# A change to a kernel

A Trainium2 kernel in raw Bass. Each change is traced through the code before it is run; then its result is given, and at the end why.

## The inputs

From the reference program:

~~~python
D_MODEL = 1024
BATCH = 1
SEQ = 1024
DEPTH = 1
DEC_BATCH = 8
DEC_SEQ = 8
PAST_LEN = 2048
PAGE_SIZE = 128
GLA_HEADS = 4
GLA_DK = 128
GLA_DV = 256
GLA_RANK = 16
GLA_TAU = 16.0
GLA_CHUNK = 64
SWA_HEADS = 16
SWA_KV_HEADS = 2
SWA_GROUP = SWA_HEADS // SWA_KV_HEADS
SWA_HEAD_DIM = 64
WINDOW = 128
SWA_BLOCK = WINDOW
PEER_HEADS = 8
PEER_NKEYS = 128
PEER_N_EXPERTS = PEER_NKEYS * PEER_NKEYS
PEER_QDIM = 256
PEER_HALF = PEER_QDIM // 2
PEER_TOPK = 16
PEER_BLOCK = 256
EPS = 1e-6
GLA_QK = GLA_HEADS * GLA_DK
GLA_V = GLA_HEADS * GLA_DV
SWA_Q = SWA_HEADS * SWA_HEAD_DIM
SWA_KV = SWA_KV_HEADS * SWA_HEAD_DIM
IN_SIZES = (GLA_QK, GLA_QK, GLA_V, GLA_V, GLA_RANK, SWA_Q, SWA_KV, SWA_KV, D_MODEL, D_MODEL)
IN_WIDTH = sum(IN_SIZES)
kernel_name = "gla_swa_sink_peer_hybrid_step"
_drawn_inputs = setup_inputs
def setup_inputs(seed: int = 0) -> dict:
    key = jax.random.key(seed)
    ks = jax.random.split(key, 24)
    f32 = jnp.float32
    nrm = lambda k, shp, s: jax.random.normal(k, shp, f32) * s
    win_buf = min(WINDOW, PAST_LEN)
    return {
        "x_prompt": nrm(ks[0], (BATCH, SEQ, D_MODEL), 1.0),
        "x_sample": nrm(ks[1], (DEC_BATCH, DEC_SEQ, D_MODEL), 1.0),
        "cache_win_k": nrm(ks[2], (DEPTH, DEC_BATCH, win_buf, SWA_KV_HEADS, SWA_HEAD_DIM), 1.0),
        "cache_win_v": nrm(ks[3], (DEPTH, DEC_BATCH, win_buf, SWA_KV_HEADS, SWA_HEAD_DIM), 1.0),
        "state_gla": nrm(ks[4], (DEPTH, DEC_BATCH, GLA_HEADS, GLA_DK, GLA_DV), 1.0),
        "norm_mix": 1.0 + nrm(ks[5], (DEPTH, D_MODEL), 0.02),
        "w_in": nrm(ks[6], (DEPTH, D_MODEL, IN_WIDTH), D_MODEL ** -0.5),
        "gla_w_decay": nrm(ks[7], (DEPTH, GLA_RANK, GLA_QK), GLA_RANK ** -0.5),
        "gla_b_decay": nrm(ks[8], (DEPTH, GLA_QK), 0.1),
        "gla_norm": 1.0 + nrm(ks[9], (DEPTH, GLA_DV), 0.02),
        "swa_sinks": nrm(ks[10], (DEPTH, SWA_HEADS), 0.5),
        "w_branch_a": nrm(ks[11], (DEPTH, GLA_V, D_MODEL), GLA_V ** -0.5),
        "w_branch_b": nrm(ks[12], (DEPTH, SWA_Q, D_MODEL), SWA_Q ** -0.5),
        "w_out": nrm(ks[13], (DEPTH, D_MODEL, D_MODEL), D_MODEL ** -0.5),
        "norm_ffn": 1.0 + nrm(ks[14], (DEPTH, D_MODEL), 0.02),
        "peer_w_q": nrm(ks[15], (DEPTH, D_MODEL, PEER_HEADS * PEER_QDIM), D_MODEL ** -0.5),
        "peer_keys1": nrm(ks[16], (DEPTH, PEER_HEADS, PEER_NKEYS, PEER_HALF), PEER_HALF ** -0.5),
        "peer_keys2": nrm(ks[17], (DEPTH, PEER_HEADS, PEER_NKEYS, PEER_HALF), PEER_HALF ** -0.5),
        "peer_u": nrm(ks[18], (DEPTH, PEER_N_EXPERTS, D_MODEL), D_MODEL ** -0.5),
        "peer_v": nrm(ks[19], (DEPTH, PEER_N_EXPERTS, D_MODEL), PEER_HEADS ** -0.5),
        "norm_final": 1.0 + nrm(ks[20], (D_MODEL,), 0.02),
    }
def setup_inputs(seed=0):
    import zlib
    import numpy as np
    out = dict(_drawn_inputs(seed))
    spreads = {}
    factors = {'gla_norm': 3.549, 'swa_sinks': 8.0, 'norm_final': 8.688, 'norm_ffn': 3.212}
    for name, (base, spread) in spreads.items():
        noise = np.random.default_rng([zlib.crc32(name.encode()), seed]).standard_normal(out[name].shape)
        drawn = base * np.exp(spread * noise) if base else spread * noise
        out[name] = __import__('jax').numpy.asarray(drawn.astype(out[name].dtype))
    for name, factor in factors.items():
        out[name] = (out[name] * factor).astype(out[name].dtype)
    return out
~~~

## The kernel

This version passes the check below. Parts that the changes do not touch are left out, as marked.

~~~python
from contextlib import ExitStack
import concourse.bass as bass
from concourse import mybir
F32 = mybir.dt.float32
F32R = mybir.dt.float32r
U32 = mybir.dt.uint32
ALU = mybir.AluOpType
ACT = mybir.ActivationFunctionType
AX_X = mybir.AxisListType.X
P = 128
D = 1024
KT = D // P
SEQ = 1024
SEQS = 8
STEPS = 8
NSAMP = SEQS * STEPS
TOK = SEQ + NSAMP
TILES = SEQ // P
BANK = 512
# ... lines 20 to 23 left out
SWA_HEADS, KV_HEADS, HD, WINDOW = 16, 2, 64, 128
GROUP = SWA_HEADS // KV_HEADS
MASKED = -1e30
HEADS, NKEYS, HALF, TOPK = 8, 128, 128, 16
# ... lines 28 to 30 left out
def wait(eng, sem, value):
    if not isinstance(value, int) or value > 0:
        eng.wait_ge(sem, value)
# ... lines 34 to 51 left out
WIDTH = 2 * P
SMALL = RANK + 2 * KV_HEADS * HD
KV = KV_HEADS * HD
LAST = TILES
# ... lines 56 to 58 left out
TOKEN_KINDS = {"v": 0, "gg": D}
FEATURE_KINDS = {"gq": 0, "gk": 4, "sq": 8, "ga": 16, "gb": 24}
CHUNKS = 1 + len(KINDS)
BLOCK = 3 * P
class Span:
    def __init__(self, first, count, before, base, stretch):
        self.first, self.count = first, count
        self.n = count * P
        self.blocks = self.n // BLOCK
        self.index = before.index + 1 if before else 0
# ... lines 69 to 91 left out
    def at(self, x):
        return self.base + self.stretch * x
# ... lines 94 to 101 left out
def merged(*streams):
    waiting = []
    for n, stream in enumerate(streams):
        place = next(stream, None)
        if place is not None:
            waiting.append((place, n, stream))
    while waiting:
        first = min(waiting, key=lambda item: item[:2])
        waiting.remove(first)
        place = next(first[2], None)
        if place is not None:
            waiting.append((max(place, first[0]), first[1], first[2]))
GROUP_TILES = 3
# ... lines 115 to 128 stand in the diff
KEYS = WINDOW + STEPS
PER_BANK = BANK // KEYS
QUAD = P // 32
LANE = 8
def layer_stage(nc, sem, i_, o_, z_tok, z_feat, z_kv, z_kT, z_b, oa_rows, ob_cols, h_rows, xn_rows, scores, d_xT):
    QSCALE = DK ** -0.5
    U_RING, V_RING = 7, 7
    RING = 3
    BR_PIECES, WO_PIECES, WQ_PIECES = KT, D // WIDTH, HEADS
    PIECES = BR_PIECES + WO_PIECES + WQ_PIECES
    x_dram, u_dram, v_dram, y_dram = i_("x"), i_("u"), i_("v"), o_["y"]
    with ExitStack() as ctx:
        def sb(name, shape, dt=F32):
            return ctx.enter_context(nc.sbuf_tensor(name, shape, dt))
# ... lines 143 to 145 left out
        iota = sb("iota", [P, P])
        iota16 = iota[:, 0:TOPK]
        keep = sb("keep", [P, 2, P])
        S = sb("S", [P, GLA_HEADS, DV])
# ... lines 150 to 155 left out
        def project_room(tag, n):
            def fill(r, sb):
# ... lines 158 to 165 left out
                late = sb(tag + "late", [P, max(3 * n, 2 * D)])
# ... lines 167 to 210 left out
        d_slot = sb("d_slot", [P, 3, DN])
# ... lines 212 to 280 left out
            r.xn = sb("f_xn", [P, 2, D])
            r.g_ffn = sb("f_g_ffn", [P, D])
            r.keys = sb("f_keys", [P, 2 * HEADS, NKEYS])
            r.q_sb = sb("f_q_sb", [P, 2, BLOCK])
            r.s_sb = sb("f_s_sb", [P, 2, GROUP_TILES, 2 * NKEYS])
            r.stat = sb("f_stat", [P, GROUP_TILES, 4])
# ... lines 287 to 292 stand in the diff
        W = shared(dense_fill)
# ... lines 294 to 301 stand in the diff
        O = pb("O", [P, D])
        U = pb("U", [P, BANK])
        o_ps = pb("e_o_ps", [P, D])
        tr_bank = pb("e_tr", [P, BANK])
        tr = tr_bank[:, 0:2 * P].rearrange("p (s n) -> p s n", s=2)
        d_tr = tr_bank[:, 2 * P:3 * P]
        d_ps = U[:, 0:DN]
        d_built_ps = U[:, :].rearrange("p (t j) -> p t j", t=BATCH)
# ... lines 310 to 317 left out
        made = sem("made")
# ... lines 319 to 396 left out
        f_turn_taken = sem("f_turn_taken")
# ... lines 398 to 410 left out
        expT_ready = sem("e_expT_ready")
# ... lines 412 to 415 left out
        w_turned = sem("e_w_turned")
        wT_ready = sem("e_wT_ready")
# ... lines 418 to 432 left out
        d_turned = sem("d_turned")
        d_turn_taken = sem("d_turn_taken")
        d_x_stored = sem("d_x_stored")
        d_u_in = [sem(f"d_u_in{s}") for s in range(D_RING)]
        d_v_in = [sem(f"d_v_in{s}") for s in range(D_RING)]
        d_oi_ready = sem("d_oi_ready")
        d_x_in, x_in_0 = f_consts, 32 * FEEDS
        d_abs, abs_0 = f_turn_taken, 4 * (LAST + 1)
        d_wj_ready, wj_ready_0 = br_taken, 2 * KT * FEEDS
        d_built, built_0 = f_s_done, 2 * HEADS * FEEDS
        d_a_taken, a_taken_0 = f_s_taken, 2 * HEADS * FEEDS
        d_g_done, g_done_0 = q_done, 2 * HEADS * FEEDS
        d_act_ready, act_ready_0 = q_ready, 2 * HEADS * FEEDS
        d_h_ready, h_ready_0 = merge_ready, KT * FEEDS
        d_o_done, o_done_0 = wo_done, WO_PIECES * (LAST + 1)
# ... lines 448 to 461 left out
        def size(g):
            return len(FEED_TILES[g])
# ... lines 464 to 472 left out
        def norm_at(g, i):
            return wo_at(g, WO_PIECES - 1, i) + 8.0
# ... lines 475 to 498 left out
        def feed(g, x):
            base, stretch = feed_at[g]
            return base + stretch * x
# ... lines 502 to 507 left out
        def scored(g, h):
            return feed(g, q_at(g, h, 1) + wide(g) + 6.0) + 0.5
        start = scored(0, 1) + 26.0
        gaps = []
        def pitch(p):
            return [us for first, us in PITCH if p >= first][-1]
        def at_slot(p):
            us = sum((min(p, until) - first) * us for (first, us), (until, _) in zip(PITCH, PITCH[1:] + ((1e9, 0.0),)) if p > first)
            return start + us + sum(extra for first, extra in gaps if p >= first)
        def tile_of(p):
# ... lines 518 to 530 stand in the diff
            if p < END:
                return at_slot((p * HEADS + h) * TOPK + k)
            if p == END:
                return at_slot(END * P + (h * (TOPK // 2) + k) * 1.5)
            return at_slot(END * P + P * 0.75 + (h * TOPK + k) * 0.5)
        def v_at(p, i):
            if p < END - 1:
                return at_slot((p + 1) * P + i)
            if p == END - 1:
                return at_slot(END * P + 0.75 * i)
            return at_slot(END * P + P * 0.75 + 0.5 * i)
        def slots(p):
            return TOPK // 2 if p == END else TOPK
        def tokens(p):
            return NSAMP if p == END else P
        def done_at(p):
            return v_at(p, tokens(p) - 1) + 2.0 * pitch(p * P)
# ... lines 548 to 556 stand in the diff
        low_items = [span.item0 + n for span in spans for n in span.low_items()]
        def stores_before(item):
            return sum(1 for n in range(item % 3, item, 3) if n not in low_items)
        def ps_of(g):
            return early_ps if g.index == 0 else late_ps
        def chunk_view(buffer, c):
            width = SMALL if c == 0 else WIDTH
            return buffer[:, 0:KT * width].rearrange("p (k n) -> p k n", k=KT)
        def quarter(buffer, c, part):
# ... lines 566 to 568 left out
        def project_rows(sp, g, r):
# ... lines 570 to 572 left out
            sp.dma_start(r.g_mix[:, :], i_("g_mix").to_broadcast([P, D])).then_inc(j_consts, 16)
# ... lines 574 to 593 left out
        def project_out(sp, g, r):
# ... lines 595 to 608 left out
            for b in range(g.blocks):
                yield out_at(n)
                col = g.first * P + b * BLOCK
# ... lines 612 to 614 left out
            for c, kind in enumerate(KINDS):
                nth = c - KINDS.index(kind)
                if kind in TOKEN_KINDS:
                    col = TOKEN_KINDS[kind] + nth * WIDTH
# ... lines 619 to 623 left out
                else:
                    for half in range(2):
                        for b in range(g.blocks):
                            yield out_at(n)
                            col = g.first * P + b * BLOCK
# ... lines 629 to 632 left out
        def project_decay_out(sp, g, r):
            for j in range(GLA_HEADS):
                yield decay_at(g, j) + 9.0 * g.blocks * g.stretch
                sp.wait_ge(b_ready, GLA_HEADS * g.index + j + 1)
                sp.dma_start(z_b[j, :, g.first * P:g.first * P + g.n], r.la).then_inc(b_stored, 16)
# ... lines 638 to 640 left out
        def after_project(sp, g):
            after_items(sp, g, g.items)
            sp.wait_ge(b_stored, 16 * GLA_HEADS * (g.index + 1))
# ... lines 644 to 656 left out
        def project_turn_act(act, g, r):
            for i in range(g.count):
                n = g.tiles0 + i
                for c in range(2):
                    yield turn_at(g, i) + 0.8 + 0.8 * c
                    act.wait_ge(j_turned, 2 * n + c + 1)
                    act.activation(r.xh[:, 4 * c:4 * c + 4, i * P:(i + 1) * P], t_ps[c], ACT.Copy).then_inc(xh_ready, 1)
# ... lines 664 to 1229 left out
        def sample_act(act):
# ... lines 1231 to 1252 left out
            for seq in range(SEQS):
                yield sample(111.5 + 3.0 * seq)
                col = (seq % 2) * BANK
# ... lines 1256 to 1261 left out
        def sample_dve(dve, chain):
# ... lines 1263 to 1286 left out
            for h in range(GLA_HEADS):
# ... lines 1288 to 1304 left out
                for seq in range(SEQS):
# ... lines 1306 to 1309 left out
                    dve.scalar_tensor_tensor(out=r.st[:, h % 2, seq, :], in0=r.st[:, h % 2, seq, :],
                                             scalar=r.last_e[:, h % 2, seq:seq + 1], in1=state_place(seq),
                                             op0=ALU.mult, op1=ALU.add).then_inc(S_ready, 1)
# ... lines 1313 to 1326 left out
            dve.tensor_tensor(r.m[:, 2, :], r.sink[:, :].to_broadcast([P, SEQS]), r.m[:, 0, :], ALU.subtract).then_inc(neg_ready, 1)
# ... lines 1328 to 1331 left out
            dve.tensor_tensor(r.s[:, :, :], r.s[:, :, :], r.m[:, 3, :].unsqueeze(2).to_broadcast([P, SEQS, KEYS]),
                              ALU.mult).then_inc(p_ready, 1)
        def sample_pe(pe):
# ... lines 1335 to 1370 left out
            def turn(seq):
                col = (seq % 2) * BANK
# ... lines 1373 to 1375 left out
                pe.transpose(X[0:STEPS, col + P:col + 2 * P], r.s[:, seq, WINDOW:KEYS], ident[:, :]).then_inc(pT_ps, 1)
# ... lines 1377 to 1398 left out
        def tiles_by(g):
            return FEED_TILES[g][-1] + 1
        def first_tile(g):
            return FEED_TILES[g][0]
# ... lines 1403 to 1407 left out
            sp.wait_ge(oa_stored, 16 * done)
            sp.wait_ge(ob_stored, 16 * done)
            if extra:
                sp.wait_ge(n_st_out, 16 * GLA_HEADS)
        def after_feed(sp, g):
            for s in range(2):
# ... lines 1414 to 1421 stand in the diff
            if g == 0:
                after_items(sp, early, early.items)
            for i, t in enumerate(feed_tiles(g)):
                if i == 2:
                    yield feed(g, oa_at(g, 0) + 2.0)
                    sp.wait_ge(f_turned, 2 * (turns_before(g) + 1))
                sp.dma_start(F.xn[:, i % 2, :], oa_rows[t]).then_inc(oa_in[i % 2], 16)
            for i, t in enumerate(feed_tiles(g)):
                sp.dma_start(F.obT[:, :, i * P:(i + 1) * P], ob_cols[t].rearrange("p (k n) -> p k n", k=KT)).then_inc(ob_in, 16)
            sp.dma_start(F.g_ffn[:, :], i_("g_ffn").to_broadcast([P, D])).then_inc(f_consts, 16)
            sp.dma_start(F.keys[:, :, :], i_("keys")).then_inc(f_consts, 16)
# ... lines 1433 to 1446 left out
        def feed_rows(sp, g):
            yield feed(g, br_at(g, KT) + 0.5)
            sp.wait_ge(br_done, 2 * KT * (g + 1))
            for i, t in enumerate(feed_tiles(g)):
                sp.dma_start(F.hs[:, i, :], x_dram[t * P:(t + 1) * P, :]).then_inc(rows_in[i], 16)
        def feed_pieces(sp, g):
            for j in range(PIECES):
# ... lines 1454 to 1457 left out
                wait(sp, piece_used, q - RING + 1)
                sp.dma_start(F.ring[:, q % RING, :], i_("w_feed")[j]).then_inc(piece_in[q % RING], 16)
        def feed_rows_out(sp, g):
            for i, t in enumerate(feed_tiles(g)):
                yield feed(g, norm_at(g, i) + 7.0)
                n = first_tile(g) + i
# ... lines 1464 to 1474 stand in the diff
                sp.wait_ge(f_s_taken, 2 * (HEADS * g + h + 1))
                rows = scores[first_tile(g):tiles_by(g), :, h * 2 * NKEYS:(h + 1) * 2 * NKEYS]
                sp.dma_start(rows.rearrange("t p n -> p t n"), F.s_sb[:, h % 2, 0:size(g), :]).then_inc(s_stored[h % 2], 16)
        def feed_turn_act(act, g):
            for what in range(2):
                for i in range(size(g)):
                    n = turns_before(g) + size(g) * what + i
                    for c in range(2):
                        yield feed(g, (norm_at(g, i) + 8.0 if what else oa_at(g, i) + 1.2) + 1.2 * c)
                        act.wait_ge(f_turned, 2 * n + c + 1)
                        act.activation((F.xnT if what else F.oaT)[:, 4 * c:4 * c + 4, i * P:(i + 1) * P],
                                       q_ps[c].rearrange("p (k n) -> p k n", k=4), ACT.Copy).then_inc(f_turn_taken, 1)
        def feed_norm_act(act, g):
            for i in range(size(g)):
                n = first_tile(g) + i
                yield feed(g, norm_at(g, i))
                act.wait_ge(h_ready, WO_PIECES * first_tile(g) + size(g) * (WO_PIECES - 1) + i + 1)
                act.wait_ge(f_turned, 2 * (turns_before(g) + size(g) + max(i - 1, 0)))
                wait(act, f_xn_stored[n % 2], 16 * (n // 2))
                act.activation(F.xn[:, n % 2, :], F.hs[:, i, :], ACT.Square, accum_out=F.stat[:, i, 0:1]).then_inc(f_sq, 1)
                yield feed(g, norm_at(g, i) + 2.5)
                act.wait_ge(f_rt_in, n + 1)
                act.activation(F.stat[:, i, 2:3], F.stat[:, i, 1:2], ACT.Sqrt).then_inc(f_rt, 1)
        def feed_query_act(act, g):
            for h in range(HEADS):
                for half in range(2):
# ... lines 1501 to 1504 left out
                    act.activation(F.q_sb[:, half, 0:size(g) * P], q_ps[half][:, 0:size(g) * P], ACT.Copy).then_inc(q_ready, 1)
        def feed_score_act(act, g):
            for h in range(HEADS):
                for half in range(2):
# ... lines 1509 to 1513 left out
                    act.activation(F.s_sb[:, h % 2, 0:size(g), half * NKEYS:(half + 1) * NKEYS], s_ps[:, 0:size(g), :], ACT.Copy).then_inc(f_s_taken, 1)
        def feed_merge(dve, chain, g):
            for j in range(KT):
# ... lines 1517 to 1520 left out
                dve.tensor_tensor(F.mT[:, j, 0:w], w_ps[0][:, 0:w], F.gates[:, j % 2, 0, 0:w], ALU.mult).then_inc(br_taken, 1)
                yield feed(g, br_at(g, j) + 2 * wide(g) + 0.5)
                dve.wait_ge(br_done, 2 * n + 2)
                dve.tensor_tensor(F.gates[:, j % 2, 1, 0:w], w_ps[1][:, 0:w], F.gates[:, j % 2, 1, 0:w], ALU.mult).then_inc(br_taken, 1)
                yield feed(g, br_at(g, j) + 2 * wide(g) + 1.0)
                dve.wait_ge(br_taken, 2 * n + 2)
                dve.tensor_tensor(F.mT[:, j, 0:w], F.mT[:, j, 0:w], F.gates[:, j % 2, 1, 0:w], ALU.add).then_inc(merge_ready, 1)
        def feed_residual(dve, g):
            for c in range(WO_PIECES):
                for i in range(size(g)):
# ... lines 1531 to 1533 left out
                    if c == 0:
                        dve.wait_ge(rows_in[i], 16 * sum(size(n) > i for n in range(g + 1)))
                    cols = slice(c * WIDTH, (c + 1) * WIDTH)
                    dve.tensor_tensor(F.hs[:, i, cols], F.hs[:, i, cols], w_ps[item % 2][:, 0:WIDTH], ALU.add).then_inc(h_ready, 1)
        def feed_norm_dve(dve, chain, g):
            for i in range(size(g)):
# ... lines 1540 to 1542 left out
                dve.tensor_scalar(F.stat[:, i, 1:2], F.stat[:, i, 0:1], 1.0 / D, EPS, ALU.mult, ALU.add).then_inc(f_rt_in, 1)
# ... lines 1544 to 1548 left out
                dve.scalar_tensor_tensor(out=F.xn[:, n % 2, :], in0=F.hs[:, i, :], scalar=F.stat[:, i, 3:4],
                                         in1=F.g_ffn[:, :], op0=ALU.mult, op1=ALU.mult).then_inc(f_xn_ready, 1)
        def feed_turn(pe, g):
            for what in range(2):
                for i in range(size(g)):
# ... lines 1554 to 1561 left out
                    for c in range(2):
                        wait(pe, f_turn_taken, 2 * (n - 1) + c + 1)
# ... lines 1564 to 1567 left out
        def feed_branches(pe, g):
            for j in range(KT):
                q, n = PIECES * g + j, KT * g + j
                for b in range(2):
# ... lines 1572 to 1574 left out
                    if j == 0 and b == 0:
                        pe.wait_ge(f_turn_taken, 2 * (turns_before(g) + size(g)))
                    elif j == 0:
                        pe.wait_ge(ob_in, 16 * tiles_by(g))
# ... lines 1579 to 1603 left out
        def feed_queries(pe, g):
            for h in range(HEADS):
                q = PIECES * g + BR_PIECES + WO_PIECES + h
                for half in range(2):
# ... lines 1608 to 1611 left out
                    pe.wait_ge(f_turn_taken, 4 * tiles_by(g))
# ... lines 1613 to 1620 left out
        def feed_scores(pe, g):
            for h in range(HEADS):
                for half in range(2):
# ... lines 1624 to 1628 left out
                    wait(pe, f_s_taken, n)
                    for i in range(size(g)):
                        last = pe.matmul(s_ps[:, i, :], F.q_sb[:, half, i * P:(i + 1) * P], F.keys[:, 2 * h + half, :],
                                         start=True, stop=True)
                    last.then_inc(f_s_done, 1)
        def unit_at(u):
# ... lines 1635 to 1658 stand in the diff
        position = {tile_of(p): p for p in range(END + 1)}
        def picked_by(n):
            dense = sum(t in DENSE for t, h in pick_order[:n])
            return n - dense, dense
        def score_loads(sp):
            for q in range(len(pick_order) // 2):
                t, h = pick_order[2 * q]
                g = feed_of(t)
# ... lines 1667 to 1674 left out
        def expert_rows(sp):
            for p in range(END + 1):
# ... lines 1677 to 1679 left out
                for s in range(2):
                    sp.wait_ge(f_xn_stored[s], 16 * ((tiles_by(g) + 1 - s) // 2))
                wait(sp, u_used, P * (p - 1))
                sp.dma_start(xn[:, p % 2, :], xn_rows[t * P:(t + 1) * P, :]).then_inc(xn_in[p % 2], 16)
                if p == 0:
                    sp.dma_start(g_final[:, :], i_("g_final").to_broadcast([P, D])).then_inc(consts, 16)
        def expert_out(sp):
            for p in range(END + 1):
                n, t = tokens(p), tile_of(p)
                yield v_at(p, 40)
                sp.wait_ge(h_stored, 16 * tiles_by(feed_of(t)))
# ... lines 1691 to 1695 left out
        def dense_rows(sp):
            yield dense_at - 2.0
            after_feed(sp, FEEDS - 1)
            sp.wait_ge(out_copied, 16 * 7)
            sp.dma_start(W.xT[:, :, :], d_xT).then_inc(d_x_in, 16)
            yield step_at(2 * WIN - 30)
            sp.wait_ge(d_h_ready, h_ready_0 + 2 * WIN - 48)
            rows = h_rows[DENSE[0] * P:DENSE[0] * P + DN, :].rearrange("(i p) d -> p i d", p=P)
            sp.dma_start(d_h[:, :, :], rows).then_inc(d_hy_in, 16)
            for i, t in enumerate(DENSE):
                yield dense_end + 16.0 + 6.0 * i
                sp.wait_ge(d_y_ready, y_ready_0 + i + 1)
                sp.dma_start(y_dram[t * P:(t + 1) * P, :], d_y[:, i, :]).then_inc(d_y_stored, 16)
        def dense_weights(sp):
            for s in range(2 * WIN):
                yield dense_at + 1.0 + s if s < D_RING else step_at(s - D_RING) + STEP_US - 2.0
                if s == 0:
                    sp.wait_ge(d_x_in, x_in_0 + 16)
                wait(sp, d_g_done, g_done_0 + s - D_RING + 1)
                sp.dma_start(W.u[:, s % D_RING, :], i_("u_dense")[s]).then_inc(d_u_in[s % D_RING], 16)
                yield dense_at + 1.5 + s if s < D_RING else step_at(s - D_RING) + 2 * STEP_US
                wait(sp, d_o_done, o_done_0 + s - D_RING + 1)
# ... lines 1718 to 1725 stand in the diff
                dve.wait_ge(d_picked, HEADS * (i + 1))
                dve.tensor_tensor(d_gate[:, :, :], d_best[:, :, :], d_best[:, :, 0:1].to_broadcast([P, HEADS, TOPK]),
                                  ALU.subtract).then_inc(d_gate_in, 1)
                yield dense_turn_at(i) + 3.0
                dve.wait_ge(d_gate_exp, i + 1)
                chain.link(dve.tensor_reduce(d_sum[:, :], d_gate[:, :, :], AX_X, ALU.add))
                chain.link(dve.reciprocal(d_sum[:, :], d_sum[:, :]))
                dve.tensor_tensor(d_gate[:, :, :], d_gate[:, :, :], d_sum[:, :].unsqueeze(2).to_broadcast([P, HEADS, TOPK]),
                                  ALU.mult).then_inc(d_w_ready, 1)
        def dense_turn(pe):
            for i in range(len(DENSE)):
                for what in range(3):
                    yield dense_turn_at(i) + 0.5 + 1.5 * what + (2.0 if what == 2 else 0.0)
                    if what == 2:
                        pe.wait_ge(d_w_ready, i + 1)
                        src = d_gate[:, :, :]
                    else:
                        pe.wait_ge(d_picked, HEADS * (i + 1))
                        src = d_keys[:, what, :, :]
                    wait(pe, d_turn_taken, 3 * i + what)
                    pe.transpose(d_tr[:, :], src.rearrange("p h k -> p (h k)"), ident[:, :]).then_inc(d_turned, 1)
        def dense_turn_act(act):
            for i in range(len(DENSE)):
                for what in range(3):
                    if what == 2:
                        yield dense_turn_at(i) + 1.0
                        act.wait_ge(d_gate_in, i + 1)
# ... lines 1753 to 1791 stand in the diff
                    count = DN * w + n
                    yield build_at(w, n) + 1.5
                    if count == 0:
                        pe.wait_ge(f_s_taken, 2 * HEADS * FEEDS)
                        pe.wait_ge(q_ready, 2 * HEADS * FEEDS)
                        pe.wait_ge(f_turn_taken, 4 * (LAST + 1))
                        pe.wait_ge(h_ready, WO_PIECES * (LAST + 1))
# ... lines 1799 to 1809 stand in the diff
            for s in range(2 * WIN):
                yield step_at(s)
                if s % WIN == 0:
                    pe.wait_ge(d_a_taken, a_taken_0 + DN // BATCH * (s // WIN + 1))
                if s == 0:
                    pe.wait_ge(d_x_in, x_in_0 + 16)
# ... lines 1816 to 1821 left out
        def dense_gelu(act):
            for s in range(2 * WIN):
                yield step_at(s) + 3.8
                act.wait_ge(d_g_done, g_done_0 + s + 1)
                wait(act, d_h_ready, h_ready_0 + s - 1)
                if s % WIN == 0:
                    act.wait_ge(d_built, built_0 + DN * (s // WIN + 1))
                act.activation(d_act[:, s % 2, :], d_ps, ACT.Gelu).then_inc(d_act_ready, 1)
        def dense_scale(dve):
            for s in range(2 * WIN):
                yield step_at(s) + 4.4
                dve.wait_ge(d_act_ready, act_ready_0 + s + 1)
                if s % WIN == 0:
                    dve.wait_ge(d_a_taken, a_taken_0 + DN // BATCH * (s // WIN + 1))
                    dve.wait_ge(d_built, built_0 + DN * (s // WIN + 1))
                wait(dve, d_o_done, o_done_0 + s - 1)
                dve.tensor_tensor(d_H[:, s % 2, :], d_act[:, s % 2, :], W.A[:, s % WIN, :], ALU.mult).then_inc(d_h_ready, 1)
        def dense_sums(pe):
            for s in range(2 * WIN):
                yield step_at(s) + STEP_US + 0.1
                pe.wait_ge(d_h_ready, h_ready_0 + s + 1)
# ... lines 1843 to 1848 left out
                last.then_inc(d_o_done, 1)
        def dense_finish(dve, chain):
            for i in range(len(DENSE)):
                yield dense_end + 2.0 * i
                dve.wait_ge(d_hy_in, hy_in_0 + 16)
                dve.wait_ge(d_o_done, o_done_0 + 2 * WIN)
# ... lines 1855 to 1860 left out
            for i in range(len(DENSE)):
                yield dense_end + 5.0 + 2.0 * i
                dve.wait_ge(d_sq, sq_0 + i + 1)
                dve.tensor_scalar(d_stat[:, i, 1:2], d_stat[:, i, 0:1], 1.0 / D, EPS, ALU.mult, ALU.add).then_inc(d_ms, 1)
            for i in range(len(DENSE)):
# ... lines 1866 to 1869 left out
                dve.scalar_tensor_tensor(out=d_y[:, i, :], in0=d_h[:, i, :], scalar=d_stat[:, i, 3:4],
                                         in1=g_final[:, :], op0=ALU.mult, op1=ALU.mult).then_inc(d_y_ready, 1)
# ... lines 1872 to 1881 left out
        def _(sp):
            streams = []
            for g, r in zip(spans, rooms):
                streams += [project_rows(sp, g, r), project_weights(sp, g, r), project_out(sp, g, r), project_decay_out(sp, g, r)]
            for t in range(TILES):
                streams += [mix_loads(sp, t), mix_out(sp, t)]
            streams += [mix_copies(sp), sample_loads(sp), sample_states(sp)]
# ... lines 1889 to 1895 stand in the diff
            sp.wait_ge(y_stored, 16 * (END + 1))
            sp.wait_ge(d_y_stored, y_stored_0 + 16 * len(DENSE))
        @block.gpsimd
        def _(pool):
            pool.memset(ident[:, :], 0.0).then_inc(pstep, 1)
            pool.wait_ge(pstep, 1)
            pool.affine_select(out=ident[:, :], in_=ident[:, :], compare_op=ALU.not_equal, fill=1.0,
                               base=0, pattern=[[-1, P]], channel_multiplier=1).then_inc(made, 1)
            pool.iota(iota[:, :], [[1, P]], base=0, channel_multiplier=0,
                      allow_small_or_imprecise_dtypes=True).then_inc(made, 1)
            pool.memset(keep[:, :, :], 1.0).then_inc(pstep, 1)
            pool.wait_ge(pstep, 2)
            pool.memset(keep[:, 0, 0:1], 0.0).then_inc(made, 1)
            pool.memset(keep[:, 1, 0:P:STEPS], 0.0).then_inc(made, 1)
            pool.memset(S[:, :, :], 0.0).then_inc(made, 1)
            pool.memset(zw[:, :, :, :], 0.0).then_inc(made, 1)
            def u_gather(t, h, k):
                count = P * t + h * slots(t) + k
                wait(pool, u_used, count - U_RING + 1)
                index = expert_pair[:, h, k:k + 1] if t == END else expert[:, t % 2, h, k:k + 1]
                pool.indirect_dma_start(u_ring[:, count % U_RING, :], None, u_dram,
                                        bass.IndirectOffsetOnAxis(ap=index, axis=0)).then_inc(u_got[count % U_RING], 16)
            def v_gather(t, i):
                count = P * t + i
                if i == 0:
                    pool.wait_ge(expT_ready, t + 1)
# ... lines 1922 to 1943 left out
        def expert_act(act):
            for t in range(END + 1):
# ... lines 1946 to 1955 left out
                act.activation(wT[:, 0:tokens(t)], tr[:, 1, 0:tokens(t)], ACT.Copy).then_inc(wT_ready, 1)
                for part in range(32 // LANE):
                    yield at(t + 1, 0, 3.2 + 2.6 * part) if part < 2 else v_at(t, lanes * LANE * (part - 1)) + 4.0 * pitch(P * t)
                    if part == 0:
                        act.wait_ge(wT_ready, t + 1)
                    if part >= 2:
                        act.wait_ge(v_used, zero_used(t, part - 2))
                    elif t:
                        act.wait_ge(v_used, zero_used(t - 1, part + 2))
                    act.activation(zw[:, part % 2, 0:lanes, 31:31 + 32 * LANE:32],
                                   wT[:, 0:tokens(t)].rearrange("p (j c) -> p j c", c=32)[:, :, LANE * part:LANE * (part + 1)],
                                   ACT.Copy).then_inc(z_ready, 1)
# ... lines 1968 to 1978 left out
        def _(act):
            act.wait_ge(made, 6)
            streams = []
# ... lines 1982 to 1989 left out
        def select(dve, chain, n):
# ... lines 1991 to 1995 left out
            if dense and h == 0:
                wait(dve, d_turn_taken, 3 * DENSE.index(tile))
# ... lines 1998 to 2054 left out
            if dense:
                dve.tensor_reduce(d_keys[:, :, h, :], hot[:, :, :, :], AX_X, ALU.add).then_inc(d_picked, 1)
                dve.wait_ge(d_picked, HEADS * DENSE.index(tile) + h + 1)
# ... lines 2058 to 2061 left out
            dve.scalar_tensor_tensor(out=expert[:, b, h, :], in0=picked[:, 0, :], scalar=float(NKEYS),
                                     in1=picked[:, 1, :], op0=ALU.mult, op1=ALU.add).then_inc(picked_ready, 1)
            if t == END:
                yield
                dve.wait_ge(picked_ready, END * HEADS + h + 1)
                chain.step(dve.tensor_copy(expert_pair[0:NSAMP, h, :], expert[0:NSAMP, b, h, 0:TOPK:2]))
                dve.tensor_copy(expert_pair[NSAMP:P, h, :], expert[NSAMP:P, b, h, 1:TOPK:2]).then_inc(paired, 1)
        def gates(dve, chain, t):
# ... lines 2070 to 2094 left out
            dve.tensor_copy(expT[:, b, 0:tokens(t)], tr[:, 0, 0:tokens(t)]).then_inc(expT_ready, 1)
# ... lines 2096 to 2100 left out
        def weights(dve, chain, t):
# ... lines 2102 to 2106 left out
            dve.tensor_tensor(wts[:, 0:n], dots[:, t % 2, 0:n], factor[:, :, :].rearrange("p h k -> p (h k)"),
                              ALU.mult).then_inc(w_ready, 1)
        def expert_dve(dve, chain):
# ... lines 2110 to 2112 left out
            def finished(steps):
                for _ in steps:
                    pass
            made = 0
            yield at(0) - 20.0
            for n in range(len(first_units)):
                finished(select(dve, chain, n))
                made += 1
# ... lines 2121 to 2131 stand in the diff
                    gating = gates(dve, chain, t) if h == 6 else iter(())
                    per = max(1, len(todo)) * (1 if slots(t) == TOPK and slot + 2 < END * HEADS else 2)
                    for k in range(slots(t)):
                        count = P * t + h * slots(t) + k
                        yield at(t, h, k)
                        if h == 0 and k == 0:
                            dve.wait_ge(xn_in[t % 2], 16 * (t // 2 + 1))
# ... lines 2139 to 2153 left out
        def finish_dve(dve, chain):
            for t in range(END + 1):
# ... lines 2156 to 2167 left out
                dve.tensor_scalar(stat[0:n, 1:2], stat[0:n, 0:1], 1.0 / D, EPS, ALU.mult, ALU.add).then_inc(out_ms, 1)
# ... lines 2169 to 2173 left out
                dve.scalar_tensor_tensor(out=yo[0:n, :], in0=hy[0:n, :], scalar=stat[0:n, 3:4],
                                         in1=g_final[0:n, :], op0=ALU.mult, op1=ALU.mult).then_inc(y_ready, 1)
        @block.vector
        def _(dve):
            chain, side, third = Chain(dve, vstep), Chain(dve, sstep), Chain(dve, dstep)
            dve.wait_ge(made, 6)
            streams = []
# ... lines 2181 to 2187 left out
            merged(*streams, expert_dve(dve, chain), finish_dve(dve, side))
        def turn_half(pe, out, source, rows):
            if rows == P:
                return pe.transpose(out[:, 0:P], source[:, :], ident[:, :])
            for part in (slice(0, rows), slice(rows, P)):
                last = pe.matmul(out[part, 0:rows], source[part, 0:rows], ident[part, part], start=True, stop=True)
            return last
        def expert_turns(pe):
            for t in range(END + 1):
                yield at(t, 6, 8 if t < END else 5)
                pe.wait_ge(idx_ready, t + 1)
                wait(pe, wT_ready, t)
                turn_half(pe, tr[:, 0, :], idxf, tokens(t)).then_inc(idx_turned, 1)
                yield at(t + 1, 0, 2)
                pe.wait_ge(w_ready, t + 1)
                pe.wait_ge(expT_ready, t + 1)
                turn_half(pe, tr[:, 1, :], wts, tokens(t)).then_inc(w_turned, 1)
        def expert_sums(pe):
            for t in range(END + 1):
                lanes = tokens(t) // 32
                for c in range(32):
                    yield v_at(t, lanes * c) + (5.0 * pitch(P * t) if c == 0 else 0.0)
                    part, at_c = divmod(c, LANE)
                    if at_c == 0:
                        pe.wait_ge(z_ready, 32 // LANE * t + part + 1)
                    if c == 0:
                        wait(pe, y_sum, t)
                    first, hot_col = P * t + lanes * c, 32 * at_c + 31 - c
                    for half in range(2):
                        cols = slice(half * BANK, (half + 1) * BANK)
                        for j in range(lanes):
                            if half == 0:
                                pe.wait_ge(v_got[(first + j) % V_RING], 16 * ((first + j) // V_RING + 1))
# ... lines 2221 to 2225 left out
        def _(pe):
            pe.wait_ge(made, 6)
            streams = []
# ... lines 2229 to 2243 left out
def stages(nc, sem, i, o):
    scratch = lambda name, shape: nc.dram_tensor(name, shape, F32, kind="Internal").ap()
# ... lines 2246 to 2255 left out
    d_xT = scratch("d_xT", (P, KT, DN))
    layer_stage(nc, sem, i, o, z_tok, z_feat, z_kv, z_kT, z_b, oa_rows, ob_cols, h_rows, xn_rows, scores, d_xT)
OUTPUTS = [("y", (TOK, D)), ("pk", (WINDOW, KV)), ("pv", (WINDOW, KV)), ("ps", (GLA_HEADS, DK, DV)),
           ("sk", (SEQS, WINDOW, KV)), ("sv", (SEQS, WINDOW, KV)), ("ss", (SEQS, GLA_HEADS, DK, DV))]
def kernel(**inputs):
# ... lines 2261 to 2278 left out
    first = np.concatenate([np.full((P, P), MASKED), window[:, P:]], 1)
    step = np.arange(P)[:, None] % STEPS
    late = np.arange(WINDOW + STEPS)[None, :]
    samp = np.where((late > step) & (late <= WINDOW + step), 0.0, MASKED)
    row, col = np.arange(NSAMP)[:, None], np.arange(NSAMP)[None, :]
# ... lines 2284 to 2322 left out
~~~

## The check

Each version is built for the chip and then run in the instruction-level simulator with its race detector on. The run must end, and the outputs must be finite and agree with the reference within bounds. A version can fail by a data race, a semaphore race, a deadlock, NaN or inf, wrong values, a read of memory that it has not written, or a refusal by the build. The simulator fills memory that was never written with NaN and refuses most reads of bytes that still belong to an earlier tile. The race detector takes semaphore waits and drains, with what follows from them, as order. Queue order serves between TensorE's matmuls and transposes, except in the row-tile case below; on another engine it does not order a compute instruction's write after an earlier compute instruction's read, whatever the distance. It also counts as data races, when nothing orders them, two engines on one PSUM bank and 32-partition quadrant, reads included; two matmuls from different row tiles of one tiling mode into one bank and quadrant; and two Pool instructions in which different Q7 cores both read or both write the same 16 partitions, the cores being counted from each operand's start partition. A wait on an engine's compute instruction covers its earlier compute instructions. Most reads of SBUF or PSUM bytes last written under another tensor's name are refused, padding included.

## Change 1, to the kernel above

~~~diff
--- before.py
+++ after.py
@@ -115,14 +115,14 @@
 FEED_TILES = ((0,), (1, 2), (3, 4, 5), (6, 7, 8))
 MIX_PHASES = ((0,), (1, 2), (3, 4, 5), (6, 7))
 FEEDS = len(FEED_TILES)
-PITCH = ((0, 2.9), (128, 3.9), (512, 3.5))
-DENSE = (4, 5)
+PITCH = ((0, 2.9), (128, 3.9), (640, 4.4))
+DENSE = (5, 6)
 GATHERED = [t for t in range(TILES) if t not in DENSE]
 END = len(GATHERED)
 DN = P * len(DENSE)
 WIN = 64
 D_RING = 3
-STEP_US, BUILD_US = 7.6, 0.55
+STEP_US, BUILD_US = 7.6, 0.45
 TURN, BATCH = 4, 8
 MIX_US = 80.0
 SAMPLE_US = 150.0
@@ -287,6 +287,7 @@
         def dense_fill(r, sb):
             r.A = sb("d_A", [P, WIN, DN])
             r.xT = sb("d_xT_sb", [P, KT, DN])
+            r.oi = sb("d_oi", [P, 2, TURN, WIN])
             r.u = sb("d_u", [P, D_RING, D])
             r.v = sb("d_v", [P, D_RING, D])
         M, N_, F = shared(mix_fill), shared(sample_fill), shared(feed_fill)
@@ -294,8 +295,8 @@
         spare = S[:, :, :].rearrange("p h e -> p (h e)")
         d_act = spare[:, 0:2 * DN].rearrange("p (s n) -> p s n", s=2)
         d_H = spare[:, 2 * DN:4 * DN].rearrange("p (s n) -> p s n", s=2)
-        d_oi = spare[:, 0:4 * WIN].rearrange("p (s n) -> p s n", s=4)
-        d_wj = spare[:, 4 * WIN:4 * WIN + 4 * P].rearrange("p (s n) -> p s n", s=4)
+        d_oi = W.oi
+        d_wj = spare.rearrange("p (s i n) -> p s i n", s=2, i=TURN)
         d_h = W.A[:, 0:8, :].rearrange("p j t -> p (j t)").rearrange("p (i n) -> p i n", i=len(DENSE))
         d_y = W.A[:, 8:16, :].rearrange("p j t -> p (j t)").rearrange("p (i n) -> p i n", i=len(DENSE))
         X = pb("X", [P, D])
@@ -518,13 +519,11 @@
             return GATHERED[p] if p < END else LAST
         def feed_of(t):
             return [g for g in range(FEEDS) if t in FEED_TILES[g]][0]
-        DENSE_FROM, DENSE_UNTIL = 20, 30
         for p in range(1, END + 1):
             g = feed_of(tile_of(p))
             if g != feed_of(tile_of(p - 1)):
-                late = p * HEADS == DENSE_UNTIL + 2
-                first = (p * HEADS - (0 if late else 2)) * TOPK
-                need = scored(g, 1) + (26.0 if late else 8.0) - at_slot(first)
+                first = (p * HEADS - 2) * TOPK
+                need = scored(g, 1) + 8.0 - at_slot(first)
                 if need > 0:
                     gaps.append((first, need))
         def at(p, h=0, k=0.0):
@@ -548,9 +547,12 @@
         def token_of(p, i):
             lanes = tokens(p) // 32
             return i % lanes, i // lanes
+        def dense_turn_at(i):
+            return at_slot((32, 37)[i] * TOPK) + 2.0
         dense_at = scored(FEEDS - 1, HEADS - 1) + 16.0
         def build_at(w, n):
-            return dense_at + (WIN * STEP_US + 8.0) * w + BUILD_US * DN * w + BUILD_US * n
+            first = max(dense_at, dense_turn_at(0) + 8.0, dense_turn_at(1) + 8.0 - BUILD_US * P)
+            return first + (WIN * STEP_US + 8.0) * w + BUILD_US * DN * w + BUILD_US * n
         def step_at(s):
             return build_at(s // WIN, DN) + 4.0 + STEP_US * (s % WIN)
         dense_end = step_at(2 * WIN - 1) + STEP_US + 8.0
@@ -1414,8 +1416,7 @@
                 sp.wait_ge(s_stored[s], 16 * HEADS // 2 * (g + 1))
                 sp.wait_ge(f_xn_stored[s], 16 * ((tiles_by(g) + 1 - s) // 2))
             sp.wait_ge(h_stored, 16 * tiles_by(g))
-            if g >= feed_of(DENSE[0]):
-                sp.wait_ge(d_x_stored, 16)
+            wait(sp, d_x_stored, 16 * sum(feed_of(t) <= g for t in DENSE))
         def feed_loads(sp, g):
             yield feed(g, 0.0)
             after_mix(sp, g)
@@ -1464,11 +1465,13 @@
                 sp.wait_ge(f_xn_ready, n + 1)
                 sp.dma_start(xn_rows[t * P:(t + 1) * P, :], F.xn[:, n % 2, :]).then_inc(f_xn_stored[n % 2], 16)
                 sp.dma_start(h_rows[t * P:(t + 1) * P, :], F.hs[:, i, :]).then_inc(h_stored, 16)
-        def feed_dense_out(sp, g):
-            yield feed(g, norm_at(g, size(g) - 1) + 12.0)
-            sp.wait_ge(f_turn_taken, 4 * tiles_by(g))
-            col = P * (DENSE[0] - first_tile(g))
-            sp.dma_start(d_xT, F.xnT[:, :, col:col + DN]).then_inc(d_x_stored, 16)
+        def feed_dense_out(sp):
+            for i, t in enumerate(DENSE):
+                g = feed_of(t)
+                yield feed(g, norm_at(g, size(g) - 1) + 12.0)
+                sp.wait_ge(f_turn_taken, 4 * tiles_by(g))
+                col = P * (t - first_tile(g))
+                sp.dma_start(d_xT[:, :, i * P:(i + 1) * P], F.xnT[:, :, col:col + P]).then_inc(d_x_stored, 16)
         def feed_scores_out(sp, g):
             for h in range(HEADS):
                 yield feed(g, q_at(g, h, 1) + wide(g) + 6.0)
@@ -1635,24 +1638,19 @@
             return at(u // HEADS, u % HEADS)
         def picks_in(slot):
             ahead = [slot + 2]
-            if DENSE_FROM <= slot < DENSE_UNTIL:
+            if slot in PAIRED_SLOTS:
                 ahead = [slot + 2, slot + 3] if slot % 2 == 0 else []
-            if slot in (DENSE_UNTIL, DENSE_UNTIL + 1):
-                ahead = []
             units = [(tile_of(u // HEADS), u % HEADS) for u in ahead if u < HEADS * (END + 1)]
-            if slot in DENSE_SLOTS:
-                n = 2 * DENSE_SLOTS.index(slot)
-                units += [(DENSE[u // HEADS], u % HEADS) for u in (n, n + 1)]
+            for n, at_slot_n in enumerate(DENSE_SLOTS):
+                if at_slot_n == slot:
+                    units += [(DENSE[u // HEADS], u % HEADS) for u in (2 * n, 2 * n + 1)]
             return units
-        DENSE_SLOTS = (21, 23, 25, 27, 28, 29, 30, 31)
+        PAIRED_SLOTS = (24, 25, 26, 27, 28, 29, 30, 31, 36, 37)
+        DENSE_SLOTS = (25, 27, 29, 31, 35, 35, 36, 36)
         first_units = [(tile_of(0), 0), (tile_of(0), 1)]
-        late_units = [(tile_of(u // HEADS), u % HEADS) for u in (DENSE_UNTIL + 2, DENSE_UNTIL + 3)]
         pick_order = list(first_units)
         pick_places = [at(0) - 20.0]
         for slot in range(HEADS * (END + 1)):
-            if slot == DENSE_UNTIL + 2:
-                pick_order += late_units
-                pick_places.append(unit_at(slot) - 20.0)
             for n, unit in enumerate(picks_in(slot)):
                 pick_order.append(unit)
                 pick_places += [unit_at(slot) + (n / len(picks_in(slot))) * (unit_at(slot + 1) - unit_at(slot))] if len(pick_order) % 2 else []
@@ -1718,8 +1716,6 @@
                 sp.dma_start(W.v[:, s % D_RING, :], i_("v_dense")[s]).then_inc(d_v_in[s % D_RING], 16)
         def window_cols(w):
             return iota[:, w * WIN:(w + 1) * WIN]
-        def dense_turn_at(i):
-            return unit_at(28) + 20.0 if i == 0 else unit_at(31) + TOPK * pitch(31 * TOPK) - 1.0
         def dense_gates(dve, chain):
             for i in range(len(DENSE)):
                 yield dense_turn_at(i)
@@ -1753,39 +1749,34 @@
                         act.activation(d_gate[:, :, :], d_gate[:, :, :], ACT.Exp).then_inc(d_gate_exp, 1)
                     yield dense_turn_at(i) + 0.8 + 1.5 * what + (2.5 if what == 2 else 0.0)
                     act.wait_ge(d_turned, 3 * i + what + 1)
-                    act.activation(d_slot[:, what, i * P:(i + 1) * P], d_tr[:, :], ACT.Copy,
-                                   scale=-1.0 if what == 0 else 1.0).then_inc(d_turn_taken, 1)
+                    act.activation(d_slot[:, what, i * P:(i + 1) * P], d_tr[:, :], ACT.Copy).then_inc(d_turn_taken, 1)
         def dense_rows_dve(dve):
+            slot_view = lambda what, n: d_slot[:, what, n:n + TURN].unsqueeze(2)
             for w in range(2):
-                for n in range(DN):
+                for n in range(0, DN, TURN):
+                    count, half = (DN * w + n) // TURN, (n // TURN) % 2
                     yield build_at(w, n)
                     if n == 0:
                         dve.wait_ge(d_x_in, x_in_0 + 16)
-                        dve.wait_ge(d_turn_taken, 3 * len(DENSE))
                         wait(dve, d_o_done, o_done_0 + WIN * w)
-                    wait(dve, d_built, built_0 + DN * w + n - TURN + 1)
-                    dve.tensor_scalar(d_wj[:, n % TURN, :], iota[:, :], d_slot[:, 1, n:n + 1], d_slot[:, 2, n:n + 1],
-                                      ALU.is_equal, ALU.mult).then_inc(d_wj_ready, 1)
+                    if n % P == 0:
+                        dve.wait_ge(d_turn_taken, 3 * (n // P + 1))
+                    wait(dve, d_built, built_0 + TURN * (count - 1))
+                    dve.tensor_tensor(d_wj[:, half, :, :], iota[:, :].unsqueeze(1).to_broadcast([P, TURN, P]),
+                                      slot_view(1, n).to_broadcast([P, TURN, P]), ALU.is_equal).then_inc(d_wj_ready, 1)
+                    dve.tensor_tensor(d_oi[:, half, :, :], window_cols(w).unsqueeze(1).to_broadcast([P, TURN, WIN]),
+                                      slot_view(0, n).to_broadcast([P, TURN, WIN]), ALU.is_equal).then_inc(d_abs, 1)
+                    dve.wait_ge(d_abs, abs_0 + count + 1)
+                    dve.tensor_tensor(d_oi[:, half, :, :], d_oi[:, half, :, :],
+                                      slot_view(2, n).to_broadcast([P, TURN, WIN]), ALU.mult).then_inc(d_oi_ready, 1)
         def dense_cols_act(act):
             for w in range(2):
-                for n in range(DN):
-                    count = DN * w + n
-                    yield build_at(w, n) + 0.1
-                    if n == 0:
-                        act.wait_ge(d_x_in, x_in_0 + 16)
-                        act.wait_ge(d_turn_taken, 3 * len(DENSE))
-                        wait(act, d_o_done, o_done_0 + WIN * w)
-                    wait(act, d_built, built_0 + count - TURN + 1)
-                    act.activation(d_oi[:, n % TURN, :], window_cols(w), ACT.Abs, bias=d_slot[:, 0, n:n + 1]).then_inc(d_abs, 1)
-                    act.wait_ge(d_abs, abs_0 + count + 1)
-                    act.activation(d_oi[:, n % TURN, :], d_oi[:, n % TURN, :], ACT.Relu, bias=keep[:, 0, 1:2], scale=-1.0
-                                   ).then_inc(d_oi_ready, 1)
-                    if n % BATCH == BATCH - 1:
-                        yield build_at(w, n) + 2.2
-                        act.wait_ge(d_built, built_0 + count + 1)
-                        wait(act, d_h_ready, h_ready_0 + WIN * w)
-                        act.activation(W.A[:, :, n - BATCH + 1:n + 1].rearrange("p j t -> p t j"),
-                                       d_built_ps[:, :, :], ACT.Copy).then_inc(d_a_taken, 1)
+                for n in range(BATCH - 1, DN, BATCH):
+                    yield build_at(w, n) + 2.4
+                    act.wait_ge(d_built, built_0 + DN * w + n + 1)
+                    wait(act, d_h_ready, h_ready_0 + WIN * w)
+                    act.activation(W.A[:, :, n - BATCH + 1:n + 1].rearrange("p j t -> p t j"),
+                                   d_built_ps[:, :, :], ACT.Copy).then_inc(d_a_taken, 1)
         def dense_build(pe):
             for w in range(2):
                 for n in range(DN):
@@ -1799,11 +1790,12 @@
                     if n % BATCH == 0:
                         wait(pe, d_a_taken, a_taken_0 + count // BATCH)
                         wait(pe, d_act_ready, act_ready_0 + WIN * w)
-                    pe.wait_ge(d_wj_ready, wj_ready_0 + count + 1)
-                    pe.wait_ge(d_oi_ready, count + 1)
+                    if n % TURN == 0:
+                        pe.wait_ge(d_wj_ready, wj_ready_0 + count // TURN + 1)
+                        pe.wait_ge(d_oi_ready, count // TURN + 1)
                     for part in range(2):
                         last = pe.matmul(d_built_ps[part * WIN:(part + 1) * WIN, n % BATCH, :],
-                                         d_oi[:, n % TURN, :], d_wj[:, n % TURN, part * WIN:(part + 1) * WIN],
+                                         d_oi[:, n // TURN % 2, n % TURN, :], d_wj[:, n // TURN % 2, n % TURN, part * WIN:(part + 1) * WIN],
                                          start=True, stop=True)
                     last.then_inc(d_built, 1)
         def dense_products(pe):
@@ -1889,7 +1881,7 @@
             for g in range(FEEDS):
                 streams += [feed_loads(sp, g), feed_gates(sp, g), feed_rows(sp, g), feed_pieces(sp, g),
                             feed_rows_out(sp, g), feed_scores_out(sp, g)]
-            streams += [feed_dense_out(sp, feed_of(DENSE[0])), dense_rows(sp), dense_weights(sp)]
+            streams += [feed_dense_out(sp), dense_rows(sp), dense_weights(sp)]
             merged(*streams, score_loads(sp), expert_rows(sp), expert_out(sp))
             sp.wait_ge(out_copied, 16 * 7)
             sp.wait_ge(n_st_out, 16 * GLA_HEADS)
@@ -2121,11 +2113,6 @@
             for t in range(END + 1):
                 for h in range(HEADS):
                     slot = HEADS * t + h
-                    if slot == DENSE_UNTIL + 2:
-                        yield at(t, h) - 20.0
-                        for n in range(len(late_units)):
-                            finished(select(dve, chain, made))
-                            made += 1
                     todo = range(made, made + len(picks_in(slot)))
                     made = todo.stop
                     picks = chained(select(dve, chain, n) for n in todo)
~~~

### Trace

1. The hunks in order.
   - Constants: `PITCH`, `DENSE` (5, 6) and `BUILD_US`. `GATHERED` becomes 0,1,2,3,4,7 and `END` stays 6.
   - `dense_fill`: new `r.oi` [128,2,4,64], 2 KiB per partition.
   - Views: `d_oi` becomes `W.oi`; `d_wj` becomes all of `S` as (2,4,128).
   - Gap rule: the `late` case goes, and the gap always sits two slots early.
   - `dense_turn_at` is now slot 32 or 37 plus 2 us; `build_at` takes a maximum.
   - `after_feed`: the `d_x_stored` count is per tile.
   - `feed_dense_out`: two DMAs into halves of `d_xT`.
   - `picks_in`, `PAIRED_SLOTS`, `DENSE_SLOTS`: new pick order, no late units.
   - `dense_turn_act`: the sign on `d_slot` row 0 is dropped.
   - `dense_rows_dve`, `dense_cols_act`, `dense_build`: the one-hots are made four tokens at a time on Vector.
   - `streams` and `expert_dve`: callers follow.

2. Do the two stores and their count agree? Tile 5 is in feed 2, column 128*(5-3)=256; tile 6 is in feed 3, column 0. `16 * sum(feed_of(t) <= g for t in DENSE)` gives 0, 0, 16, 32. Each store waits `f_turn_taken` 4*6=24 or 4*9=36, so `xnT` is complete. `dense_rows` calls `after_feed(sp, FEEDS - 1)` and needs 32 before it loads `d_xT`, so both halves have landed.

3. Does the pick order keep pairs together? Units 0 to 25 are in after slot 23. Slot 24 adds 26,27; slot 25 adds dense 5:0,1; this alternates to slot 31, where 5:6,7 enter, giving 42 entries. Slots 32 to 34 add 34,35,36. Slot 35 adds 37 and then 6:0..3. Slot 36 adds 38,39 and 6:4..7; slot 37 adds none. Slot 38 adds 40, and the order goes on to 55. Every even position starts a pair of one tile with h even. Tile 6 scores are wanted at slot 35, ahead of slot 38, where the gap rule could put a gap; whether feed 3 is placed early enough rests on the `feed_at` lines left out.

4. `d_wj` and `d_oi` storage. `spare` has 1024 floats and 2*4*128=1024, so it fits. It now overlaps `d_act` (0:512) and `d_H` (512:1024). Gelu waits `d_built` at the full window before writing `d_act`, and `dense_scale` waits it before `d_H`. For w=1 the Vector stream waits `o_done_0 + 64`, which covers the 64 sums and, through `d_h_ready`, the scales and gelus. `d_oi` is written after `d_x_in`, which follows the last feed's stores. Each half of `d_oi` is written whole, under that name, before the matmul reads it.

5. Ring counts. count=0 waits `built_0 - 4`; count=2 waits `built_0 + 4`, the four matmul pairs that used half 0; count=63 waits `built_0 + 248`, the end of count 61, the previous user of half 1. The matmul at n=0 waits `wj_ready_0 + 1` and `d_oi_ready` 1; n=4 waits 2. In the second window n=0 has DN*w+n=256, count 64, and waits 65. These agree.

6. Same-engine hazards and values. The multiply re-reads `d_oi` on Vector; the Trainium skill's VectorE page says back-to-back order there does not make read-after-write safe, and `dve.wait_ge(d_abs, abs_0 + count + 1)` supplies the wait. `d_abs` is now raised by Vector after 36 increments by Scalar; those precede `d_x_in`, so the PE wait for 36 is not met by the new ones. (iota==i)*weight times (iota==j) is the same product as before, and row 0 positive suits `is_equal`. The operands are float32 SBUF views starting at partition 0, legal for Vector.

7. Removed waits in `dense_cols_act`. `d_x_in`, `d_turn_taken` and `d_o_done` go, but the remaining copy writes `W.A` after `d_built` and, for w=1, `d_h_ready` at 64. `d_built` follows Vector's `d_x_in`. The PSUM bank `U` is guarded by `d_a_taken` at each batch of 8. This closes.

8. Moved turns: `d_tr` is columns 256:384 of `tr_bank`, the bank that holds `tr`. With T = `at_slot(512)`, turn 0 is T+2. PE transposes stand at T+2.5, T+4.0 and T+7.5. Scalar's third copy out of `d_tr` stands at T+2+0.8+3.0+2.5 = T+8.3. `expert_turns` for t=3 yields `at(4, 0, 2)` = `at_slot(514)`; pitch there is 3.9, so T+7.8. No gap lies between; the next place where the gap rule could put one is 608. PE therefore issues the third dense transpose and then the `wts` transpose into the same bank.

9. Is the `wts` transpose held until Scalar has read `d_tr`? Its waits are `w_ready` 4 and `expT_ready` 4, neither being `d_turn_taken`. Inside the dense turn, `wait(pe, d_turn_taken, 3 * i + what)` covers only the first two copies. `w_ready` comes from Vector's `weights`, which could cover the third copy only through a Scalar or `d_turn_taken` wait later than T+8.3. The printed Vector wait on the turn count is in `select` for the next dense tile's h=0, which is slot 35. `d_w_ready` precedes the third transpose and so says nothing of its copy.

10. Did the old placement differ? The old second turn was taken from slot 31 plus 16 pitches less 1, while slot 32 carried the `late` gap, which could push the expert work of slot 32 behind that copy. That separation is gone. The Scalar step feeding `weights` lies in lines left out; since its consumer on PE is placed at T+7.8, its place should be before the copy at T+8.3, leaving the copy unordered. The Trainium skill's PSUM page says two engines on one bank and quadrant collide even at disjoint columns.

11. Turn 1 at slot 37: its third copy is at slot 37 plus 8.3 us, and the next `tr` write is the idx transpose at slot 38, k=8, about 85 us later. It needs `idx_ready` from the gating that starts with slot 38, whose waits are left out. Distance in time alone is not an order, but this place has more work between.

12. Weighing: ring reuse, overlays, counts and values close. The exposed place is PE's `wts` transpose for t=3 against Scalar's copy of the third `d_tr`, a bank conflict with no printed order. Late feed 3 scores are a weaker threat of deadlock. The forecast is a data race on `tr_bank`, with the hidden Scalar placement as the remaining doubt.

Verdict before the run: it fails with a data race (chance of passing: 34 in 100).

### Result

The version failed with a data race.

~~~text
PsumBankConflict: PSUM bank conflict (core 0): Activation READ(e_tr) and the earlier PE WRITE(e_tr) both use PSUM bank 7, partitions 0-31, and nothing orders them: the earlier instruction is PE instruction #7683 and engine Activation is only synchronized with PE instructions through #7682.
Prior Instruction I-29932 :  PE Matmult wait:S[e_expT_ready]>=4 out=[dt.float32@e_tr_set+128:[[512, 128], [1, 128]]] in=[dt.float32@ident_set:[[128, 128], [1, 128]], dt.float32@e_wts_set:[[128, 128], [1, 128]]] start_tensor_calc=True stop_tensor_calc=True is_transpose=True tile_size=(128, 128) tile_position=(0, 0)  update:S[e_w_turned]++1
Current Instruction I-11260 : ACT Activation wait:S[d_turned]>=3 out=[dt.float32@d_slot_set+512:[[768, 128], [1, 128]]] in=[dt.float32@e_tr_set+256:[[512, 128], [1, 128]], 0, 1, 0] func=ActivationFunctionType.Copy  update:S[d_turn_taken]++1
~~~

## Trying a fix

Steps 8 and 9 found it: PE #7683 is the `wts` transpose, `e_expT_ready` 4; Activation's third copy, `d_turned` 3, knows PE through #7682. Turn 0 must follow `wT_ready` 4, its copies precede the next `tr` write. Waiting at T+7.8 alone risks deadlock.

~~~diff
--- before.py
+++ after.py
@@ -549,5 +549,5 @@
             return i % lanes, i // lanes
         def dense_turn_at(i):
-            return at_slot((32, 37)[i] * TOPK) + 2.0
+            return at_slot((32 * TOPK + 6, 37 * TOPK)[i]) + 2.0
         dense_at = scored(FEEDS - 1, HEADS - 1) + 16.0
         def build_at(w, n):
@@ -1739,4 +1739,6 @@
                         pe.wait_ge(d_picked, HEADS * (i + 1))
                         src = d_keys[:, what, :, :]
+                    if what == 0:
+                        pe.wait_ge(wT_ready, 4)
                     wait(pe, d_turn_taken, 3 * i + what)
                     pe.transpose(d_tr[:, :], src.rearrange("p h k -> p (h k)"), ident[:, :]).then_inc(d_turned, 1)
@@ -2185,4 +2187,6 @@
                 pe.wait_ge(idx_ready, t + 1)
                 wait(pe, wT_ready, t)
+                if t == 4:
+                    pe.wait_ge(d_turn_taken, 3 * len(DENSE))
                 turn_half(pe, tr[:, 0, :], idxf, tokens(t)).then_inc(idx_turned, 1)
                 yield at(t + 1, 0, 2)
~~~

Turn 0 now starts at T+25.4, after the `wts` transpose at T+7.8 and, likely, the `wT` copy before T+12.5. `wT_ready` 4 orders that copy before PE writes the bank; `d_turn_taken` 6 orders all dense copies before the idx transpose at slot 38. Both waits name work placed earlier, so a deadlock is unlikely. Feed 3 scores at slot 35 and storage declared in left-out lines remain the doubt. Chance of passing: 72 in 100.

The patched version passed the check.

The patched version passed; it was not run on a chip. The fault is cured by order: turn 0 moves six picks later, behind `wT_ready` 4. Neither the move nor either wait was tested alone; the idx wait at `t == 4` guards turn 1's unproven place and may be redundant. "risks deadlock", like the `wT` copy's place, rests on left-out Scalar lines. The literal 4s fit only turns placed between the `wts` transpose at slot 32 and the idx transpose at slot 38.

## Why change 1 failed

The rule is that PSUM is guarded by bank and quadrant, not by address: `tr` and `d_tr` are disjoint columns of one `tr_bank`, so a PE write there and another engine's access need an order by semaphore, whichever of the two comes first. The patch puts the `wts` transpose first: the copies wait for `d_turned`, which covers it. The Trainium skill's PSUM page says that such a pair collides on a chip when the two accesses meet in time, and the reader can get wrong data. Before the change the old second turn's third copy was placed ahead of that transpose in estimated time. That version passed, so the two were ordered, but the printed lines do not show by which wait.

The trace in hindsight. The forecast was right. Steps 8 and 9 decided it, and their placements recount correctly. Step 10 rested on left-out Scalar lines for its "its place should be before the copy"; the message settles that nothing ordered the two. Its account of the old placement, "could push", was a guess and is not settled. Step 11 left turn 1 open, and no run shows a failure there. The deadlock doubt of steps 3 and 12 over feed 3 is answered for this check by the patched version, which keeps the pick order and passed. Two statements are incomplete. Step 9 speaks of one printed Vector wait on the turn count, while `dense_rows_dve` also prints `dve.wait_ge(d_turn_taken, 3 * (n // P + 1))`; that wait is placed after the `wts` transpose, so it changes nothing. Step 11's 85 us is 24 pitches of 3.9 less 8.3 and leaves out any gap at slot 38, so it is a lower bound.

To carry over. When a change moves work in time among streams merged by estimated times, list every user of each shared PSUM bank near the new place and find, for any two of them on different engines and in one quadrant, an order by semaphore one way or the other, even at disjoint columns.
